# A change to a kernel

A Trainium2 kernel in Tile. Each change is traced through the code before it is run; then its result is given, and at the end why.

## The inputs

From the reference program:

~~~python
D_MODEL = 1024
BATCH = 1
SEQ = 1024
DEPTH = 1
DEC_BATCH = 8
DEC_SEQ = 1
PAST_LEN = 8192
PAGE_SIZE = 128
D_A = D_MODEL
CHUNK = 128
GW_A = 128
G_A = D_A // GW_A
D_B = D_MODEL
H_B = 16
BW_B = D_B // H_B
CONV_W = 4
C_RG = 8.0
EPS = 1e-6
SPLIT_SIZES = (D_A, D_A, D_A, D_B, D_B, D_MODEL, D_MODEL)
SPLIT_IDX = tuple(int(s) for s in np.cumsum(SPLIT_SIZES)[:-1])
D_IN = int(sum(SPLIT_SIZES))
kernel_name = "hybrid_gmlp_rglru_decoder_step"
_drawn_inputs = setup_inputs
def setup_inputs(seed: int = 0) -> dict:
    key = jax.random.key(seed)
    ks = jax.random.split(key, 24)
    f32 = jnp.float32
    n = lambda k, shape, s: jax.random.normal(k, shape, f32) * s
    a0 = jax.random.uniform(ks[19], (DEPTH, D_B), f32, 0.9, 0.999)
    p = a0 ** (1.0 / C_RG)
    lam = jnp.log(p) - jnp.log1p(-p)
    return {
        "x_prompt": n(ks[0], (BATCH, SEQ, D_MODEL), 1.0),
        "x_sample": n(ks[1], (DEC_BATCH, DEC_SEQ, D_MODEL), 1.0),
        "c_prompt": n(ks[2], (BATCH, D_MODEL), 1.0),
        "c_sample": n(ks[3], (DEC_BATCH, D_MODEL), 1.0),
        "state_rglru_h": n(ks[4], (DEPTH, DEC_BATCH, D_B), 0.5),
        "state_conv": n(ks[5], (DEPTH, DEC_BATCH, CONV_W - 1, D_B), 1.0),
        "w_ada": n(ks[6], (DEPTH, D_MODEL, 3 * D_MODEL), 0.5 * D_MODEL ** -0.5),
        "b_ada": n(ks[7], (DEPTH, 3 * D_MODEL), 0.01),
        "norm_g": 1.0 + n(ks[8], (DEPTH, D_MODEL), 0.05),
        "w_in": n(ks[9], (DEPTH, D_MODEL, D_IN), D_MODEL ** -0.5),
        "v_norm_g": 1.0 + n(ks[10], (DEPTH, D_A), 0.05),
        "w_s": n(ks[11], (DEPTH, G_A, CHUNK, CHUNK), CHUNK ** -0.5),
        "b_s": 1.0 + n(ks[12], (DEPTH, G_A, CHUNK), 0.1),
        "conv_w": n(ks[13], (DEPTH, CONV_W, D_B), CONV_W ** -0.5),
        "conv_b": n(ks[14], (DEPTH, D_B), 0.01),
        "w_rg_a": n(ks[15], (DEPTH, H_B, BW_B, BW_B), BW_B ** -0.5),
        "b_rg_a": n(ks[16], (DEPTH, D_B), 0.01),
        "w_rg_x": n(ks[17], (DEPTH, H_B, BW_B, BW_B), BW_B ** -0.5),
        "b_rg_x": n(ks[18], (DEPTH, D_B), 0.01),
        "lam": lam,
        "w_pa": n(ks[20], (DEPTH, D_A, D_MODEL), D_A ** -0.5),
        "w_pb": n(ks[21], (DEPTH, D_B, D_MODEL), D_B ** -0.5),
        "w_out": n(ks[22], (DEPTH, D_MODEL, D_MODEL), D_MODEL ** -0.5),
        "final_g": 1.0 + n(ks[23], (D_MODEL,), 0.05),
    }
def setup_inputs(seed=0):
    import zlib
    import numpy as np
    out = dict(_drawn_inputs(seed))
    spreads = {}
    factors = {'b_s': 4.782, 'b_rg_a': 31.678, 'b_rg_x': 8.0}
    for name, (base, spread) in spreads.items():
        noise = np.random.default_rng([zlib.crc32(name.encode()), seed]).standard_normal(out[name].shape)
        drawn = base * np.exp(spread * noise) if base else spread * noise
        out[name] = __import__('jax').numpy.asarray(drawn.astype(out[name].dtype))
    for name, factor in factors.items():
        out[name] = (out[name] * factor).astype(out[name].dtype)
    return out
~~~

## The kernel

This version passes the check below. Parts that the changes do not touch are left out, as marked.

~~~python
from contextlib import ExitStack
import concourse.bass as bass
import concourse.tile as tile
from concourse import mybir
from concourse.masks import make_identity
from concourse._compat import with_exitstack
F32 = mybir.dt.float32
F32R = mybir.dt.float32r
AF = mybir.ActivationFunctionType
ALU = mybir.AluOpType
P = 128
D = 1024
KT = D // P
NP = 1024
NS = 8
T = NP + NS
NT = NP // P
CH = T // 3
QW = T // 4
QP = NP // 4
HT = T // 2
HD = 512
NF = 2
EPS = 1e-6
EVAC_PRIO = 400
C_RG = 8.0
NSLOT = 36
O_U, O_V, O_GA, O_XB, O_GB, O_ZA, O_ZB = (i * D for i in range(7))
V_SH, V_SC, V_NG, V_CB, V_BE, V_BO, V_LAM, V_CW, V_END = 0, 8, 16, 24, 32, 40, 48, 56, 88
class InOrder:
    def __init__(self, tc, eng, on):
        self.tc, self.eng, self.on = tc, eng, on
    def __getattr__(self, name):
        f = getattr(self.eng, name)
        def call(*args, **kwargs):
            ins = f(*args, **kwargs)
            if self.on[0]:
                self.last = self.tc.keep_in_program_order(ins).ins
            return ins
        return call
@with_exitstack
# ... lines 42 to 75 left out
):
    nc = tc.nc
    in_order = [False]
    V, A, TE = (InOrder(tc, e, in_order) for e in (nc.vector, nc.scalar, nc.tensor))
    G, S = (InOrder(tc, e, in_order) for e in (nc.gpsimd, nc.sync))
    const = ctx.enter_context(tc.tile_pool(name="const", bufs=1))
    slots = ctx.enter_context(tc.tile_pool(name="slots", bufs=NSLOT))
    sml = ctx.enter_context(tc.tile_pool(name="sml", bufs=2))
    psp = [None]
    drm = ctx.enter_context(tc.tile_pool(name="drm", bufs=1, space=bass.MemoryType.DRAM))
    win = w_in[0]
    wada = w_ada[0]
    def ctile(shape, name, dt=F32):
        return const.tile(shape, dt, tag=name, name=name)
    def slot(name, shape=None, dt=F32):
        t = slots.tile([P, T], dt, tag="s", name=name)
        if shape is None:
            return t[:, 0:T]
        n = 1
        for d in shape[1:]:
            n *= d
        v = t[:, 0:n]
        if len(shape) == 3:
            v = v.rearrange("p (a b) -> p a b", a=shape[1])
        elif len(shape) == 4:
            v = v.rearrange("p (a b c) -> p a b c", a=shape[1], b=shape[2])
        return v
    def bank(name):
        if pairs_of_banks[0]:
            return pair_bank(name)[:, 0, :]
        return psp[0].tile([P, HD], F32, tag="ps", name=name)
    def pair_bank(name):
        return psp[0].tile([P, 2, HD], F32, tag="pp", name=name)
    phase = ExitStack()
    ctx.push(phase)
    pairs_of_banks = [False]
    aux, wst = [None], [None]
    def new_phase(bufs=8):
        phase.close()
        pairs_of_banks[0] = bufs == 4
        psp[0] = phase.enter_context(
            tc.tile_pool(
                name="psp", bufs=bufs, space=bass.MemoryType.PSUM, reuse_waits="tile"
            )
        )
        for pool, name in ((wst, "wst"), (aux, "aux")):
            pool[0] = phase.enter_context(tc.tile_pool(name=name, bufs=4, reuse_waits="tile"))
    new_phase()
    def half_tile(name):
        return aux[0].tile([P, HT], F32, tag="fk", name=name, bufs=5 if pairs_of_banks[0] else 3)
    def tok8(tt):
        return tt // 2 * QW + tt % 2 * P
    def tok(tt):
        return (tt % 4) // 2 * QW + tt % 2 * P
    def split(hi, lo, src, eng=None):
        A.activation(hi, src, AF.Copy)
        (eng or V).tensor_tensor(lo, src, hi.bitcast(F32), ALU.subtract)
    last_w = [None]
    def load_raw(name, shape, parts):
        raw = wst[0].tile(shape, F32, tag="raw", name=f"raw_{name}", bufs=4)
        for dst, src in parts(raw):
            last_w[0] = S.dma_start(out=dst, in_=src).ins
        return raw
    def load_split(name, shape, parts):
        raw = load_raw(name, shape, parts)
        hi = wst[0].tile(shape, F32R, tag="wf", name=f"hi_{name}", bufs=4)
        lo = wst[0].tile(shape, F32R, tag="wf", name=f"lo_{name}", bufs=4)
        split(hi[:], lo[:], raw[:])
        return hi, lo
    def load_w(name, w2d, col):
        return load_split(
            name,
            [P, KT, P],
            lambda r: [(r[:], w2d[:, col : col + P].rearrange("(k p) n -> p k n", p=P))],
        )
    def product(name, w, xs):
        hi, lo = w
        for c in range(3):
# ... lines 154 to 156 left out
            for k in range(KT):
                xh, xl = xs[k]
                for lhs, rhs in ((hi, xh), (hi, xl), (lo, xh)):
                    TE.matmul(
                        ps[:, :CH], lhs[:, k, :], rhs[:, sl], start=(n == 0), stop=(n == 3 * KT - 1)
                    )
# ... lines 163 to 169 left out
    def warm(n):
        for _ in range(n):
            TE.matmul(wup[:, 0:P], ident, ident, start=True, stop=True)
    pre_act = ctile([P, 2], "pre_act")
    A.activation(pre_act, nhalf, AF.Silu)
    def inv_rms(name, ss, rows, n):
        ms = sml.tile([P, 8], F32, tag="ms", name=f"ms_{name}", bufs=4)
        rs = sml.tile([P, 8], F32, tag="rs", name=f"rs_{name}", bufs=4)
        V.tensor_scalar(ms[:rows, :n], ss, 1.0 / D, EPS, ALU.mult, ALU.add)
        G.tensor_tensor(
            rs[:rows, :n], ms[:rows, :n], nhalf[:rows, 0:1].broadcast_to([rows, n]), ALU.pow
        )
        return rs[:rows, :n]
    crow = sml.tile([72, P], F32, tag="rows", name="crow", bufs=5)
    nc.sync.dma_start(out=crow[0:64, :], in_=c_sample.rearrange("b (k p) -> (b k) p", p=P))
    nc.sync.dma_start(out=crow[64:72, :], in_=c_prompt.rearrange("b (k p) -> (b k) p", p=P))
    def ada_parts(kt, half):
        rows = wada[half * HD : (half + 1) * HD]
        return lambda r: [
            (
                r[:, :, j * P : (j + 1) * P],
                rows[:, j * D + kt * P : j * D + (kt + 1) * P].rearrange("(k p) n -> p k n", p=P),
            )
            for j in range(2)
        ]
    def ada_raw(kt):
        out = []
        for q in range(2):
            if kt < 8:
                raw = slot(f"raw_ada{kt}_{q}", [P, 4, 2 * P])
            else:
                raw = wst[0].tile([P, 4, 2 * P], F32, tag="raw", name=f"raw_ada{kt}_{q}", bufs=4)
            for dst, src in ada_parts(kt, q)(raw):
                last_w[0] = nc.sync.dma_start(out=dst, in_=src).ins
            out.append(raw)
        return out
    adas = {}
    def ada_hi(kt, q):
        hi = wst[0].tile([P, 4, 2 * P], F32R, tag="wf", name=f"hi_ada{kt}_{q}", bufs=4)
        A.activation(hi[:], adar[kt][q][:], AF.Copy)
        adas[kt, q] = [hi]
    def ada_lo(kt, q):
        lo = wst[0].tile([P, 4, 2 * P], F32R, tag="wf", name=f"lo_ada{kt}_{q}", bufs=4)
        V.tensor_tensor(lo[:], adar[kt][q][:], adas[kt, q][0][:].bitcast(F32), ALU.subtract)
        adas[kt, q].append(lo)
    def ada_split(kt, q):
        ada_hi(kt, q)
        ada_lo(kt, q)
# ... lines 218 to 229 left out
    junk = ctile([P, D], "junk", mybir.dt.bfloat16)
    def x_src(tt):
        return x_prompt[0, tt * P : (tt + 1) * P, :] if tt < NT else x_sample[:, 0, :]
    xts = {}
    def x_load(tt):
        if tt in (6, 7):
            xt = aux[0].tile([P, D], F32, tag="x", name=f"x{tt}", bufs=2)
        else:
            xt = slot(f"x{tt}", [P, D])[0 : P if tt < NT else NS]
        xts[tt] = xt
        if tt in (6, 7):
            with tc.issue_after(last_w[0]):
                last_w[0] = nc.sync.dma_start(out=xt, in_=x_src(tt)).ins
        else:
            last_w[0] = nc.sync.dma_start(out=xt, in_=x_src(tt)).ins
    xrs = {}
    def x_sq(tt):
        rows = P if tt < NT else NS
        ss = xrs[tt] = sml.tile([P, 1], F32, tag="ssx", name=f"ssx{tt}", bufs=4)[:rows]
        A.activation(junk[:rows], xts[tt], AF.Square, accum_out=ss)
    def x_ms(tt):
        xrs[tt] = inv_rms(f"x{tt}", xrs[tt], P if tt < NT else NS, 1)
    def x_rms(tt):
        x_sq(tt)
        x_ms(tt)
    def x_scale(tt, eng):
        eng.tensor_scalar(xts[tt], xts[tt], xrs[tt], None, ALU.mult)
    vec = ctile([P, V_END], "vec")
    def vec_load(eng, parts):
        a = parts[0][0]
        e = parts[-1][0] + parts[-1][1].shape[0] // P
        vrow = sml.tile([e - a, P], F32, tag="rows", name=f"vrow{a}", bufs=5)
        for off, src in parts:
            if isinstance(src, tuple):
                c0 = src[2]
                with tc.issue_after(last_w[0]):
                    for q in range(2):
                        eng.dma_start(
                            out=vrow[off - a : off - a + KT, 64 * q : 64 * q + 64],
                            in_=src[q].rearrange("(k p) -> k p", p=P)[:, c0 : c0 + 64],
                        )
                continue
            n = src.shape[0] // P
            if eng is not G:
                with tc.issue_after(last_w[0]):
                    eng.dma_start(
                        out=vrow[off - a : off - a + n, :], in_=src.rearrange("(k p) -> k p", p=P)
                    )
                continue
            eng.dma_start(
                out=vrow[off - a : off - a + n, :], in_=src.rearrange("(k p) -> k p", p=P)
            )
        return vrow, a, e
    def vec_fin(vrow, a, e):
        ps = bank(f"vec{a}")
        TE.transpose(ps[:, 0 : e - a], vrow, ident[0 : e - a, 0 : e - a])
        A.activation(vec[:, a:e], ps[:, 0 : e - a], AF.Copy)
# ... lines 287 to 290 left out
    def wv_raw(kt):
        raw = wvr[kt] = wst[0].tile([P, 2, HD], F32, tag="raw", name=f"raw_wv{kt}", bufs=4)
        for half in range(2):
            c0 = O_V + half * HD
            last_w[0] = nc.sync.dma_start(
                out=raw[:, half], in_=win[kt * P : (kt + 1) * P, c0 : c0 + HD]
            ).ins
# ... lines 298 to 310 left out
        ps = adaps[kt]
# ... lines 312 to 320 left out
    def ada_full(kt, q):
        if q == 0:
            adaps[kt] = bank(f"ada{kt}")
        for k in range(4):
            TE.matmul(
                adaps[kt][0:9, 0 : 2 * P],
                scf[:, 4 * q + k, 0:9],
                adar[kt][q][:, k, :],
                start=(q == 0 and k == 0),
                stop=(q == 1 and k == 3),
            )
    ats = {}
    def ada_at(kt):
        ps = adaps[kt]
        at = ats[kt] = sml.tile([9, 2, P], F32, tag="at", name=f"at{kt}", bufs=1)
        atv = at[:].rearrange("p j n -> p (j n)")
        if kt < NF:
            A.activation(atv, ps[0:9, 0 : 2 * P], AF.Copy)
        else:
            A.activation(atv, ps[32:41, 0 : 2 * P], AF.Copy)
            V.tensor_tensor(atv, ps[0:9, 0 : 2 * P], atv, ALU.add)
    def ada_ss(kt):
        ps, at = adaps[kt], ats[kt]
# ... lines 344 to 356 left out
    def make_ht(kt, t0, n):
        ps = bank(f"ht{kt}_{t0}")
        for j in range(n):
            TE.transpose(ps[:, j * P : (j + 1) * P], xts[t0 + j][:, kt * P : (kt + 1) * P], ident)
        return ps, kt, t0, n
    def h_tile(kt, half):
        if (kt, half) not in h:
            h[kt, half] = slots.tile([P, 2, HT], F32R, tag="s", name=f"h{kt}_{half}")
        return h[kt, half]
    def runs(t0, n):
        if n == 4 and t0 % 4 == 0:
            return [(0, n)]
        out, a = [], t0
        while a < t0 + n:
            b = min(t0 + n, a // 2 * 2 + 2)
            out.append((a - t0, b - a))
            a = b
        return out
    def put_h(ps, kt, t0, n, mid=None, *args):
        a8, s8 = av[:, kt, 8:9], sv[:, kt, 8:9]
        hf = sml.tile([P, HD], F32, tag="hf", name=f"hf{kt}_{t0}", bufs=1)[:, 0 : n * P]
        parts = []
# ... lines 379 to 397 left out
    def make_h(kt, t0, n):
        put_h(*make_ht(kt, t0, n))
    def make_hs():
        ps = bank("hts")
# ... lines 402 to 426 left out
    def wv_hi(kt, half):
        t = slot(f"wv{kt}_{half}", [P, 2, HD], F32R)
        wv[kt, half] = (t[:, 0], t[:, 1])
        return t[:, 0], wvr[kt][:, half]
    def wv_lo(kt, half):
        hi, lo = wv[kt, half]
        V.tensor_tensor(lo, wvr[kt][:, half], hi.bitcast(F32), ALU.subtract)
    def wv_split(kt, half):
        A.activation(*wv_hi(kt, half), AF.Copy)
        wv_lo(kt, half)
    def tok_mm(ps, xhl, whl, k, rows, c0, sl, passes=(0, 1, 2)):
        xh, xl = xhl
        wh, wl = whl
        for j in passes:
            a, b = ((xh, wh), (xh, wl), (xl, wh))[j]
            TE.matmul(
                ps[0:rows, 0 : sl.stop - sl.start],
                a[:, c0 : c0 + rows],
                b[:, sl],
                start=(k == 0 and j == 0),
                stop=(k == KT - 1 and j == 2),
            )
    def packed_mm(ps, pk, whl, k, sl):
        for j, b in enumerate(whl):
            TE.matmul(
                ps[0:41, 0 : sl.stop - sl.start],
                pk[:, k, 0:41],
                b[:, sl],
                start=(k == 0 and j == 0),
                stop=(k == KT - 1 and j == 1),
            )
    def unpack(dst, ps, n):
        A.activation(dst, ps[32 : 32 + n, :], AF.Copy)
        V.tensor_tensor(dst, ps[0:n, :], dst, ALU.add)
    h0s = slice(0, HD)
    vps = {}
    def v_mm(kt, tts, half):
        for tt in tts:
            if (tt, half) not in vps:
                vps[tt, half] = bank(f"v{tt}_{half}")
        for j in range(3):
            for tt in tts:
                ht = h[kt, tt // 4]
                hx = (ht[:, 0], ht[:, 1])
                tok_mm(vps[tt, half], hx, wv[kt, half], kt, P, tok(tt), h0s, (j,))
# ... lines 472 to 532 left out
    for kt in range(2, KT):
# ... lines 534 to 566 left out
        v_mm(kt, (1, 2) if kt == 2 else (0, 1, 2), 1)
    in_order[0] = False
    vl1 = vec_load(
        nc.sync,
# ... lines 571 to 578 left out
    vec_fin(*vl1)
    ssv = ctile([P, NT, 2], "ssv")
    vd = drm.tile([NP, D], F32, tag="vd", name="vd")
    def v_evac(tt, half, ps):
        st = half_tile(f"vst{tt}_{half}")[:, 0:HD]
        V.tensor_copy(st, ps)
        A.activation(junk[:, 0:HD], ps, AF.Square, accum_out=ssv[:, tt, half : half + 1])
        nc.sync.dma_start(out=vd[tt * P : (tt + 1) * P, half * HD : (half + 1) * HD], in_=st)
    vsr = slot("vsr", [P, D])[0:NS]
    def v_tile(tt, half):
        ps = bank(f"v{tt}_{half}")
        for k in range(KT):
            if tt < NT:
                ht = h[k, tt // 4]
                tok_mm(ps, (ht[:, 0], ht[:, 1]), wv[k, half], k, P, tok(tt), h0s)
            else:
                packed_mm(ps, hsp, wv[k, half], k, h0s)
        if tt < NT:
            v_evac(tt, half, ps)
        else:
            unpack(vsr[:, half * HD : (half + 1) * HD], ps, NS)
    def ht3(k0):
        ps = bank(f"ht3_{k0}")
        for j in range(4):
            c0 = (k0 + j) * P
            TE.transpose(ps[:, j * P : (j + 1) * P], xts[3][:, c0 : c0 + P], ident)
        for j in range(4):
            put_h(ps[:, j * P : (j + 1) * P], k0 + j, 3, 1)
    x_load(8)
    for tt in range(3):
# ... lines 609 to 621 left out
    for tt in range(4, 8):
# ... lines 623 to 625 left out
    for tt in (4, 5, 6):
        v_tile(tt, 1)
    v_tile(8, 1)
    vss = ctile([P, 1], "vss")
    A.activation(junk[:NS], vsr, AF.Square, accum_out=vss[:NS])
    rvs = inv_rms("vs", vss[:NS], NS, 1)
    vgb = slot("vgb", [P, D])[0:NS]
    with tc.issue_after(last_w[0]):
        nc.sync.dma_start(out=vgb, in_=v_norm_g[0].partition_broadcast(NS))
    A.activation(vsr, vsr, AF.Copy, scale=rvs)
    V.tensor_tensor(vsr, vsr, vgb, ALU.mult)
    nc.sync.dma_start(out=chunk_v_sample[0, :, 0, :], in_=vsr)
    vst = ctile([P, KT, NS], "vst")
    vgc = ctile([P, KT], "vgc")
    w00 = ctile([P, KT], "w00")
    def spatial_consts():
        ones1 = sml.tile([1, P], F32, tag="rows", name="ones1", bufs=5)
        G.memset(ones1, 1.0)
        vgr = sml.tile([KT, P], F32, tag="rows", name="vgr", bufs=5)
        w0r = sml.tile([1, KT], F32, tag="w0r", name="w0r", bufs=1)
        with tc.issue_after(last_w[0]):
            nc.sync.dma_start(out=vgr, in_=v_norm_g[0].rearrange("(k p) -> k p", p=P))
            nc.sync.dma_start(out=w0r, in_=w_s[0, :, 0, 0:1].rearrange("g o -> o g"))
        pst = consts_pair[:, 0]
        TE.matmul(pst[:, 80 : 80 + KT], ones1, w0r, start=True, stop=True)
        for k in range(KT):
            TE.transpose(
                pst[:, k * NS : (k + 1) * NS], vsr[0:NS, k * P : (k + 1) * P], ident[0:NS, 0:NS]
            )
        TE.transpose(pst[:, 64 : 64 + KT], vgr, ident[0:KT, 0:KT])
        rg_transposes()
        A.activation(w00, pst[:, 80 : 80 + KT], AF.Copy)
        A.activation(vst, pst[:, 0:64].rearrange("p (k b) -> p k b", k=KT), AF.Copy)
        A.activation(vgc, pst[:, 64 : 64 + KT], AF.Copy)
    HF = {}
    def x_forms(kp):
        a11, a21 = h[kp, 0], h[kp, 1]
        a12, a22 = h[kp + 4, 0], h[kp + 4, 1]
        f1 = slots.tile([P, 2, HT], F32, tag="s", name=f"f1_{kp}")
        f2 = slots.tile([P, 2, HT], F32, tag="s", name=f"f2_{kp}")
        f3 = slots.tile([P, 2, HT], F32, tag="s", name=f"f3_{kp}")
        for dst, a in ((f1[:, 1], a21), (f2[:, 1], a22), (f1[:, 0], a11), (f2[:, 0], a12)):
            G.tensor_tensor(dst, a[:, 0].bitcast(F32), a[:, 1].bitcast(F32), ALU.add)
        def form(name, src):
            t = slots.tile([P, 2, HT], F32R, tag="s", name=f"{name}_{kp}")
            split(t[:, 0], t[:, 1], src)
            HF[name, kp] = t
        V.tensor_tensor(f3[:, 0], f1[:, 1], f2[:, 1], ALU.add)
        form("S1", f3[:, 0])
# ... lines 675 to 679 left out
        form("S4", f2[:, 0])
        HF["A11", kp], HF["A12", kp], HF["A22", kp] = a11, a12, a22
    ya, yb, mg = [], [], []
    sbs, xbs, scan_out = {}, {}, {}
    conv_out = {}
    def spill(tag):
        return [drm.tile([P, T], F32, tag=f"{tag}{m}", name=f"{tag}{m}") for m in range(KT)]
    yad, ybd, zad, zbd, mbd = (spill(n) for n in ("yad", "ybd", "zad", "zbd", "mbd"))
    NSPLIT = 4
    ybs = {
        (i, j): drm.tile([P, T], F32, tag=f"ybs{i}_{j}", name=f"ybs{i}_{j}")
# ... lines 691 to 693 left out
    ofm = ctile([P, 20, KT], "ofm")
    def q4(t):
        return t[:, 0:T].rearrange("p (q x) -> p q x", q=4)
    FORMS = ("p1", "p6", "p5", "p2", "p7", "p3", "p4")
    XOF = {"p1": "A11", "p6": "S2", "p5": "S1", "p2": "A12", "p7": "S3", "p3": "S4", "p4": "A22"}
# ... lines 699 to 706 left out
    def load_unit(u):
        kind, m = u
        out = []
        for j, off in enumerate(pairs[kind]):
            raw = wst[0].tile([P, 2, HD], F32, tag="raw", name=f"raw_{kind}{m}_{j}", bufs=4)
            c0 = off + m * P
            last_w[0] = S.dma_start(
                out=raw[:].rearrange("p a (k n) -> p (a k) n", n=P),
                in_=win[:, c0 : c0 + P].rearrange("(k p) n -> p k n", p=P),
            ).ins
            out.append(raw)
        wr[u] = out
    def sums(u, f):
        rx, ry = wr[u][0:2]
        first = u == units[0]
        if f == ("p4" if first else "p6"):
            t = wst[0].tile([P, 2, HD], F32, tag="wt", name=f"wt_{u[0]}{u[1]}", bufs=1)
# ... lines 724 to 735 left out
    def prep(u, f):
# ... lines 737 to 746 left out
        w = wst[0].tile([P, 2, HD], F32R, tag="wf", name=f"wf_{u[0]}{u[1]}{f}", bufs=3)
# ... lines 748 to 767 left out
    def h2(t):
        return t.rearrange("p (c x) -> p c x", c=2)
    FIRST = ("p1", "p4", "p2", "p6", "p5", "p7", "p3")
# ... lines 771 to 773 left out
    def ahead(n, step):
        if n < len(stages):
            step(*stages[n])
# ... lines 777 to 783 left out
        def copy_out(key, src):
            t[key] = half_tile(f"{key}_{name}")
            A.activation(h2(t[key][:]), src, AF.Copy)
# ... lines 787 to 820 left out
    t1s, t3s, zys, zxs = {}, {}, {}, {}
    def use_g(m):
        def use(which, half, src):
            sl = slice(half * HT, (half + 1) * HT)
            if which == "x":
                d = h2(t3s[m][:, sl])
                V.tensor_tensor(d, src, d, ALU.mult)
            else:
                if half == 1:
                    t1s[m] = slot(f"t1_{m}")
                return t1s[m][:, sl]
        return use
    def silu(t):
        A.activation(t, t, AF.Silu)
    def z_store(out, half, d):
        S.dma_start(out=out[:, half * HT : (half + 1) * HT], in_=d[:])
    def z_late(m, step):
        if step == 0:
            z_x(m, 0, zxs.pop(m))
            return
        for half, d in zys[m][step - 1 : step]:
            A.activation(d[:], d[:], AF.Sigmoid)
            later.append(lambda half=half, d=d: z_store(zbd[m], half, d))
    def use_z(m):
        zys[m] = []
        def use(which, half, src):
            if which == "y":
                zys[m].append((half, src))
                return src[:]
            if half == 0:
                zxs[m] = src
            else:
                z_x(m, 1, src)
        return use
    def z_x(m, half, src):
        d = half_tile(f"za{m}_{half}")
        A.activation(h2(d[:]), src, AF.Sigmoid)
        later.append(lambda: z_store(zad[m], half, d))
    def use_r(i):
        def use(which, half, src):
            if which == "x":
                if half == 0:
                    xbs[i] = slot(f"xb{i}", [P, NP + 3])
                    G.memset(xbs[i][:, 0:3], 0.0)
                c0 = 3 + half * HD
                A.activation(
                    xbs[i][:, c0 : c0 + HD].rearrange("p (c x) -> p c x", c=2),
                    src[:, :, 0:QP],
                    AF.Copy,
                )
                A.activation(
                    ofm[:, 12 + 4 * half : 16 + 4 * half, i].rearrange("p (c x) -> p c x", c=2),
                    src[:, :, QP:QW],
                    AF.Copy,
                )
# ... lines 876 to 881 left out
    def v_load(g):
        vg = slot(f"vg{g}", [P, NT, P])
        S.dma_start(
            out=vg,
            in_=vd[:, g * P : (g + 1) * P].rearrange("(n p) c -> p n c", p=P),
        )
        wsr = aux[0].tile([P, 2, P], F32, tag="c1", name=f"wsr{g}", bufs=2)
        S.dma_start(out=wsr[:, 0], in_=w_s[0, g])
        S.dma_start(out=wsr[:, 1], in_=b_s[0, g].partition_broadcast(P))
        vn[g] = {"v": vg, "w": wsr}
    def v_mask(g):
        wsr = vn[g]["w"]
        G.affine_select(
            out=wsr[:, 0],
            in_=wsr[:, 0],
            pattern=[[-1, P]],
            compare_op=ALU.is_ge,
            fill=0.0,
            base=0,
            channel_multiplier=1,
        )
    def v_scale(g):
        vg = vn[g]["v"]
        vf = vg
        V.tensor_tensor(
            vf,
            vf,
            rsv[:].rearrange("p (j o) -> p j o", o=1).broadcast_to([P, NT, P]),
            ALU.mult,
        )
    def v_hi(g):
        vnh = slot(f"vnh{g}", [P, NT, P], F32R)
        A.activation(vnh, vn[g]["v"], AF.Copy)
        vn[g]["h"] = vnh
    def v_lo(g):
        vg, vnh = vn[g]["v"], vn[g]["h"]
        vnl = vn[g]["l"] = slot(f"vnl{g}", [P, NT, P], F32R)
        V.tensor_tensor(vnl, vg, vnh.bitcast(F32), ALU.subtract)
    def v_wst(g):
        wsr = vn[g]["w"]
        ps = pair_bank(f"wst{g}")
        TE.transpose(ps[:, 0, 0:P], wsr[:, 0], ident)
        def fin():
            wsb = aux[0].tile([P, 2, P], F32R, tag="c2", name=f"wsb{g}", bufs=1)
            split(wsb[:, 0], wsb[:, 1], ps[:, 0, 0:P])
            vn[g]["b"] = wsb
        later.append(fin)
    def sp_mm(g):
        vnl, wsr, vnh, wsb = (vn[g][k] for k in "lwhb")
        bsb = wsr[:, 1]
        ps = pair_bank(f"sp{g}")
        for n in range(NT):
            d = ps[:, n // 4, n % 4 * P : (n % 4 + 1) * P]
            for j, (v, w) in enumerate(((vnh, 0), (vnh, 1), (vnl, 0))):
                TE.matmul(d, v[:, n, :], wsb[:, w, :], start=(j == 0), stop=(j == 2))
        def fin():
            t3 = t3s[g] = slot(f"t3_{g}")
            bv = bsb.rearrange("p (o t) -> p o t", o=1).broadcast_to([P, 2, P])
            for b in range(2):
                for q in range(2):
                    V.scalar_tensor_tensor(
                        q4(t3)[:, 2 * b + q, 0:QP].rearrange("p (j t) -> p j t", j=2),
                        ps[:, b, q * QP : (q + 1) * QP].rearrange("p (j t) -> p j t", j=2),
                        vgc[:, g : g + 1],
                        bv,
                        ALU.mult,
                        ALU.add,
                    )
            V.scalar_tensor_tensor(
                q4(t3)[:, :, QP:QW],
                vst[:, g, :].rearrange("p (q x) -> p q x", q=4),
                w00[:, g : g + 1],
                bsb[:, 0:1].rearrange("p (o t) -> p o t", o=1).broadcast_to([P, 4, 2]),
                ALU.mult,
                ALU.add,
            )
        later.append(fin)
    def y_a(g):
        V.tensor_tensor(t3s[g][:], t3s[g][:], t1s[g][:], ALU.mult)
        later.append(lambda: S.dma_start(out=yad[g], in_=t3s[g]))
    def col(off, i):
        return vec[:, off + i : off + i + 1]
    crg = ctile([P, KT], "crg")
    ncrg = ctile([P, KT], "ncrg")
    pre = ctile([P, KT, NS], "pre")
    sth = ctile([P, 256], "sth")
    h0v = sth[:, 0:64].rearrange("p (b k) -> p k b", b=NS)
    rgrows = []
    def load_rgconsts():
        strow = sml.tile([64, P], F32, tag="rows", name="strow", bufs=5)
        srow = [sml.tile([96, P], F32, tag="rows", name=f"srow{j}", bufs=5) for j in range(2)]
        scv = state_conv[0].rearrange("b w (k p) -> (b w k) p", p=P)
        with tc.issue_after(last_w[0]):
            nc.sync.dma_start(
                out=strow, in_=state_rglru_h[0].rearrange("b (k p) -> (b k) p", p=P)
            )
            for j in range(2):
                nc.sync.dma_start(out=srow[j], in_=scv[j * 96 : (j + 1) * 96, :])
            nc.sync.dma_start(out=conv_sample[0, :, 0:2, :], in_=state_conv[0, :, 1:3, :])
        rgrows.extend([strow, srow])
    def rg_transposes():
        strow, srow = rgrows
        pss = consts_pair[:, 1]
        TE.transpose(pss[:, 0:64], strow, ident[0:64, 0:64])
        for j in range(2):
            TE.transpose(pss[:, 64 + 96 * j : 160 + 96 * j], srow[j], ident[0:96, 0:96])
    def do_rgconsts():
        pss = consts_pair[:, 1]
        A.activation(sth, pss[:, 0:256], AF.Copy)
        stv = sth[:, 64:256].rearrange("p (b w k) -> p w k b", b=NS, w=3)
        def taps(off):
            return (
                vec[:, off : off + KT].rearrange("p (k o) -> p k o", o=1).broadcast_to([P, KT, NS])
            )
        V.tensor_tensor(pre, stv[:, 0], taps(V_CW), ALU.mult)
        for k in (1, 2):
            V.tensor_tensor(stv[:, k], stv[:, k], taps(V_CW + 8 * k), ALU.mult)
        V.tensor_tensor(pre, pre, taps(V_CB), ALU.add)
        for k in (1, 2):
            V.tensor_tensor(pre, pre, stv[:, k], ALU.add)
        lamv = vec[:, V_LAM : V_LAM + KT]
        le = ctile([P, KT], "le")
        A.activation(le, lamv, AF.Abs)
        A.activation(le, le, AF.Exp, scale=-1.0)
        l1 = ctile([P, KT], "l1")
        V.tensor_scalar(l1, le, 2.0, None, ALU.add)
        V.reciprocal(l1, l1)
        V.tensor_tensor(l1, l1, le, ALU.mult)
        l2 = ctile([P, KT], "l2")
        V.tensor_tensor(l2, l1, l1, ALU.mult)
        l3 = ctile([P, KT], "l3")
        V.tensor_scalar(l3, l2, 1.0 / 15, 1.0 / 13, ALU.mult, ALU.add)
        for n in (11, 9, 7, 5, 3, 1):
            V.tensor_tensor(l3, l3, l2, ALU.mult)
            V.tensor_scalar(l3, l3, 1.0 / n, None, ALU.add)
        V.tensor_tensor(l3, l3, l1, ALU.mult)
        V.tensor_scalar(l3, l3, 2.0, None, ALU.mult)
        V.tensor_scalar(l2, lamv, -1.0, 0.0, ALU.mult, ALU.max)
        V.tensor_tensor(l3, l3, l2, ALU.add)
        V.tensor_scalar(crg, l3, C_RG, None, ALU.mult)
        V.tensor_scalar(ncrg, l3, -C_RG, None, ALU.mult)
    rgw = {}
    def load_rg(i):
        t = rgw[i] = aux[0].tile([P, 4, 64], F32, tag="c1", name=f"rgw{i}", bufs=2)
        for wr_, order in ((w_rg_a, (0, 3)), (w_rg_x, (1, 2))):
            for hd, c in enumerate(order):
                for r in (0, 64):
                    S.dma_start(out=t[r : r + 64, c, :], in_=wr_[0, 2 * i + hd])
    def rg_split(i):
        bdt = aux[0].tile([P, 2, 2 * P], F32R, tag="c3", name=f"bdt{i}", bufs=1)
        split(bdt[:, 0], bdt[:, 1], rgw[i][:].rearrange("p c j -> p (c j)"))
        rgw[i] = [bdt[:, j].rearrange("p (g n) -> p g n", g=2) for j in range(2)]
    def conv(i, half, taps):
        if half == 0 and taps[0] == 0:
            conv_out[i] = [slot(f"xc{i}")]
        xx, xc = xbs[i], conv_out[i][0]
        c0 = half * HD
        d = xc[:, c0 : c0 + HD]
        for k in taps:
            x = xx[:, c0 + k : c0 + k + HD]
            if k == 0:
                A.activation(d, x, AF.Identity, bias=col(V_CB, i), scale=col(V_CW, i))
            else:
                V.scalar_tensor_tensor(d, x, col(V_CW + 8 * k, i), d, ALU.mult, ALU.add)
    def conv_s(i):
        xx, xc = xbs[i], conv_out[i][0]
        V.scalar_tensor_tensor(
            xc[:, NP:T], ofm[:, 12:20, i], col(V_CW + 24, i), pre[:, i, :], ALU.mult, ALU.add
        )
        V.tensor_copy(ofm[:, 1:4, i], xx[:, NP : NP + 3])
    def conv_split(i, hd):
        xc = conv_out[i][0]
        xt = slot(f"x{'eo'[hd]}{i}", dt=F32R)
        conv_out[i].append(xt)
        r, q = (slice(0, 64), slice(64, P))[:: 1 - 2 * hd]
        A.activation(xt[r], xc[r], AF.Copy)
        V.tensor_tensor(xt[q], xc[r], xt[r].bitcast(F32), ALU.subtract)
# ... lines 1059 to 1063 left out
        ps = pair_bank(f"rg{i}_{hd}_{c}")
# ... lines 1065 to 1074 left out
        def fin():
            to = slice(64 * hd, 64 * hd + 64)
            for g in range(2):
                rows = slice(64 * (g ^ hd), 64 * (g ^ hd) + 64)
                A.activation(
                    h2(gates[i][g][to, c * HT : (c + 1) * HT]),
                    ps[rows, :, 0:QW],
                    AF.Sigmoid,
                    bias=vec[rows, (V_BE, V_BO)[hd] + i : (V_BE, V_BO)[hd] + i + 1],
                )
# ... lines 1085 to 1114 left out
    def y_rnn(i):
        gr, th = scan_out[i, "g"], scan_out[i]
        g4 = q4(gr)
        V.tensor_tensor(
            g4[:, :, 0:QP], g4[:, :, 0:QP], th[:, 0:NP].rearrange("p (q x) -> p q x", q=4), ALU.mult
        )
        V.tensor_tensor(
            g4[:, :, QP:QW], g4[:, :, QP:QW], th[:, NP:T].rearrange("p (q x) -> p q x", q=4), ALU.mult
        )
        if NSPLIT <= i < KT - 1:
            later.append(lambda: S.dma_start(out=ybd[i], in_=gr))
    def y_hi(i):
        A.activation(scan_out[i][:].bitcast(F32R), scan_out[i, "g"], AF.Copy)
        S.dma_start(out=ybs[i, 0], in_=scan_out[i][:])
    def y_lo(i):
        gr = scan_out[i, "g"]
        V.tensor_tensor(gr[:].bitcast(F32R), gr, scan_out[i], ALU.subtract)
        S.dma_start(out=ybs[i, 1], in_=gr)
    def yb_load2(k):
        out = []
        for j in range(2):
            t = slot(f"yb{'hl'[j]}{k}", dt=F32R)
            G.dma_start(out=t, in_=ybs[k, j])
            out.append(t)
        yb.append(tuple(out))
    def do_states(_, w):
        pso = [bank(f"pso{j}") for j in range(2)]
        orow = [sml.tile([96, P], F32, tag="rows", name=f"orow{j}", bufs=5) for j in range(2)]
        ofv = ofm[:].rearrange("p q k -> p (q k)")
        for j, (a, n) in enumerate(((0, 96), (96, 64))):
            TE.transpose(pso[j][0:n, 0:P], ofv[:, a : a + n], ident)
            A.activation(orow[j][0:n, :], pso[j][0:n, 0:P], AF.Copy)
        for dst, a, n in (
            (h_prompt[0].rearrange("b (k p) -> (b k) p", p=P), 0, 8),
            (conv_prompt[0, 0].rearrange("w (k p) -> (w k) p", p=P), 8, 24),
            (h_sample[0].rearrange("b (k p) -> (b k) p", p=P), 32, 64),
        ):
            nc.sync.dma_start(out=dst, in_=orow[0][a : a + n, :])
        for b in range(NS):
            nc.sync.dma_start(
                out=conv_sample[0, b, 2].rearrange("(k p) -> k p", p=P),
                in_=orow[1][b * 8 : b * 8 + 8, :],
            )
    pg = []
    gts = {}
    def do_gate(k, w):
        if k == 0:
            pg.extend((bank("pg0"), bank("pg1")))
        for j, wj in enumerate(w):
            for half in range(2):
                TE.matmul(
# ... lines 1166 to 1171 left out
        if k == KT - 1:
            gsm = gts["s"] = slot("gsm", [P, D])[0:9]
            gbc = gts["p"] = slot("gbc", [P, D])
            grow = drm.tile([1, D], F32, tag="grow", name="grow")
# ... lines 1176 to 1182 left out
    def y_load(name, src, out, k):
        yr = slot(f"{name}r{k}")
        S.dma_start(out=yr, in_=src[k])
        out.append(yr)
    def y_split(name, out, k):
        yh, yl = slot(f"{name}h{k}", dt=F32R), slot(f"{name}l{k}", dt=F32R)
        split(yh, yl, out[k])
        out[k] = (yh, yl)
    def do_pb(m, w):
        sb = slot(f"sb{m}")
        with tc.issue_after(last_w[0]):
            nc.sync.dma_start(out=sb, in_=zbd[m])
        for ps, sl in product(f"pb{m}", w, yb):
            V.tensor_tensor(sb[:, sl], ps, sb[:, sl], ALU.mult)
        nc.sync.dma_start(out=mbd[m], in_=sb)
# ... lines 1198 to 1203 left out
        for ps, sl in product(f"pa{m}", w, ya):
# ... lines 1205 to 1236 left out
    def fetch_split():
# ... lines 1238 to 1244 left out
        else:
            hi, lo = (
                wst[0].tile([P, KT, P], F32R, tag="wf", name=f"{kind}{i}_{j}", bufs=4) for j in range(2)
# ... lines 1248 to 1251 left out
    new_phase(bufs=4)
    load_unit(units[0])
    v_tile(7, 1)
    for kp in range(3):
# ... lines 1256 to 1270 left out
    def do(f, *args):
        return lambda: f(*args)
    def at(t, f, *args):
        side.setdefault(t, []).append(do(f, *args))
    def silu_of(tiles, k):
        silu(tiles[k] if tiles is t1s else tiles[k, "g"])
    def recurrent(i):
        n = pos["R", i]
        at(n + 5, conv, i, 0, (0, 1))
        at(n + 6, conv, i, 0, (2, 3))
        at(n + 6, rg_split, i)
        at(n + 7, conv, i, 1, (0, 1, 2))
        at(n + 8, conv, i, 1, (3,))
        at(n + 8, conv_s, i)
        at(n + 8, conv_split, i, 0)
        at(n + 10, gate, i, 0, 0)
        at(n + 9, conv_split, i, 1)
        at(n + 11, gate, i, 0, 1)
        at(n + 12, gate, i, 1, 0)
        at(n + 13, gate, i, 1, 1)
        last = i + 1 == KT
        at(n + 15 + 4 * last, silu_of, scan_out, i)
        if i > 0:
            at(n + 15 + 4 * last, silu_of, t1s, i - 1)
            if not last:
                at(n + 17, y_a, i - 1)
        steps = ("tanh", "in", "exp", "sq", "mul", "sqrt", "gin", "scan", "end")
        last = i + 1 == KT
        when = (14, 15, 15, 16, 17, 17, 18, 19, 20) if last else (14, 15, 16, 17, 18, 18, 19, 20, 22)
        for t, step in zip(when, steps):
            at(n + t, chain, i, step)
        if not last:
            at(n + 23, y_rnn, i)
        if i < NSPLIT:
            at(n + 24, y_hi, i)
            at(n + 25, y_lo, i)
        if i + 1 < KT:
            at(n + 9, load_rg, i + 1)
    def spatial(g, n):
        at(n - 9, v_load, g)
        at(n - 7, v_mask, g)
        at(n - 7, v_wst, g)
        at(n - 7, v_scale, g)
        at(n - 6, v_hi, g)
        at(n - 5, v_lo, g)
        at(n - 3, sp_mm, g)
    for i in range(KT):
        recurrent(i)
        spatial(i, pos["G", i] + 5 * (i + 1 == KT))
        for step in range(3):
            at(pos["Z", i] + 5 + step, z_late, i, step)
    start = pos["G", KT - 1]
# ... lines 1323 to 1330 left out
    users = {"R": use_r, "Z": use_z, "G": use_g}
    for n, u in enumerate(units):
        if n == 1:
            in_order[0] = True
        if n + 1 < len(units):
            load_unit(units[n + 1])
# ... lines 1337 to 1351 left out
    def wo_load(k):
        raw = load_raw(f"wo{k}", [P, D], lambda r: [(r[:], w_out[0][k * P : (k + 1) * P, :])])
        hi, lo = slot(f"woh{k}", [P, D], F32R), slot(f"wol{k}", [P, D], F32R)
        split(hi[:], lo[:], raw[:])
        wo[k] = (hi, lo)
# ... lines 1357 to 1377 left out
    def y_dst(tt):
        return y_prompt[0, tt * P : (tt + 1) * P, :] if tt < NT else y_sample[:, 0, :]
    def halves(step):
        return [slice(c, c + step) for c in range(0, D, step)]
    xr, ssq = {}, {}
    def residual(tt, ps, sl, n):
        rows = P if tt < NT else NS
        if tt not in xr:
            xr[tt] = aux[0].tile([P, D], F32, tag="xr", name=f"xr{tt}", bufs=3)[0:rows]
            with tc.issue_after(last_w[0]):
                nc.sync.dma_start(out=xr[tt], in_=x_src(tt))
            ssq[tt] = sml.tile([P, 4], F32, tag="sso", name=f"sso{tt}", bufs=4)
# ... lines 1390 to 1406 left out
        else:
            ms = sml.tile([P, 1], F32, tag="ms", name=f"ms_o{tt}", bufs=4)[0:rows]
            rs = sml.tile([P, 1], F32, tag="rs", name=f"rs_o{tt}", bufs=4)[0:rows]
# ... lines 1410 to 1413 left out
    def finish(tt):
        rs = ssq[tt]
        c = 640
        V.tensor_scalar(xr[tt][:, 0:c], xr[tt][:, 0:c], rs, None, ALU.mult)
        A.activation(xr[tt][:, c:D], xr[tt][:, c:D], AF.Copy, scale=rs)
        for sl in (slice(0, c), slice(c, D)) if tt < NT else (slice(0, D),):
            nc.sync.dma_start(out=y_dst(tt)[:, sl], in_=xr[tt][:, sl])
# ... lines 1421 to 1424 left out
        for tt, half in first:
            tok_mm(po[tt, half], mg[k], wo[k], k, P, tok8(tt), hs[half])
    for tt, half in first:
# ... lines 1428 to 1436 left out
    for tt, n, sl in work:
        ps = bank(f"o{tt}_{n}")
# ... lines 1439 to 1446 left out
_INS = [
# ... lines 1448 to 1451 left out
_OUTS = [
# ... lines 1453 to 1455 left out
def kernel(**inputs):
# ... lines 1457 to 1461 left out
    for name in _INS:
        a = np.ascontiguousarray(inputs[name])
        arrays[f"in_{name}_dram"] = a
        args.append(
            nc.dram_tensor(
# ... lines 1467 to 1469 left out
    for i, shape in enumerate(_OUTS):
        args.append(nc.dram_tensor(f"out_{i}_dram", shape, F32, kind="ExternalOutput").ap())
# ... lines 1472 to 1476 left out
~~~

## The check

Each version is built for the chip and then run in the instruction-level simulator with its race detector on. The run must end, and the outputs must be finite and agree with the reference within bounds. A version can fail by a data race, a semaphore race, a deadlock, NaN or inf, wrong values, a read of memory that it has not written, or a refusal by the build. The simulator fills memory that was never written with NaN and refuses most reads of bytes that still belong to an earlier tile. Tile gives a tile its slot at its first write; tiles of one tag take their slots in the order in which the code first writes them, while other ready work may be reordered; a deadlock over slots is found when the kernel is built. The race detector takes semaphore waits and drains, with what follows from them, as order. Queue order serves between TensorE's matmuls and transposes, except in the row-tile case below; on another engine it does not order a compute instruction's write after an earlier compute instruction's read, whatever the distance. It also counts as data races, when nothing orders them, two engines on one PSUM bank and 32-partition quadrant, reads included; two matmuls from different row tiles of one tiling mode into one bank and quadrant; and two Pool instructions in which different Q7 cores both read or both write the same 16 partitions, the cores being counted from each operand's start partition. A wait on an engine's compute instruction covers its earlier compute instructions. Most reads of SBUF or PSUM bytes last written under another tensor's name are refused, padding included.

## Change 1, to the kernel above

~~~diff
--- before.py
+++ after.py
@@ -22,7 +22,6 @@
 HD = 512
 NF = 2
 EPS = 1e-6
-EVAC_PRIO = 400
 C_RG = 8.0
 NSLOT = 36
 O_U, O_V, O_GA, O_XB, O_GB, O_ZA, O_ZB = (i * D for i in range(7))
@@ -130,7 +129,7 @@
     def split(hi, lo, src, eng=None):
         A.activation(hi, src, AF.Copy)
         (eng or V).tensor_tensor(lo, src, hi.bitcast(F32), ALU.subtract)
-    last_w = [None]
+    last_w, last_a = [None], [None]
     def load_raw(name, shape, parts):
         raw = wst[0].tile(shape, F32, tag="raw", name=f"raw_{name}", bufs=4)
         for dst, src in parts(raw):
@@ -180,7 +179,7 @@
             rs[:rows, :n], ms[:rows, :n], nhalf[:rows, 0:1].broadcast_to([rows, n]), ALU.pow
         )
         return rs[:rows, :n]
-    crow = sml.tile([72, P], F32, tag="rows", name="crow", bufs=5)
+    crow = sml.tile([72, P], F32, tag="rows", name="crow", bufs=4)
     nc.sync.dma_start(out=crow[0:64, :], in_=c_sample.rearrange("b (k p) -> (b k) p", p=P))
     nc.sync.dma_start(out=crow[64:72, :], in_=c_prompt.rearrange("b (k p) -> (b k) p", p=P))
     def ada_parts(kt, half):
@@ -258,7 +257,7 @@
     def vec_load(eng, parts):
         a = parts[0][0]
         e = parts[-1][0] + parts[-1][1].shape[0] // P
-        vrow = sml.tile([e - a, P], F32, tag="rows", name=f"vrow{a}", bufs=5)
+        vrow = sml.tile([e - a, P], F32, tag="rows", name=f"vrow{a}", bufs=4)
         for off, src in parts:
             if isinstance(src, tuple):
                 c0 = src[2]
@@ -582,7 +581,9 @@
     def v_evac(tt, half, ps):
         st = half_tile(f"vst{tt}_{half}")[:, 0:HD]
         V.tensor_copy(st, ps)
-        A.activation(junk[:, 0:HD], ps, AF.Square, accum_out=ssv[:, tt, half : half + 1])
+        last_a[0] = A.activation(
+            junk[:, 0:HD], ps, AF.Square, accum_out=ssv[:, tt, half : half + 1]
+        ).ins
         nc.sync.dma_start(out=vd[tt * P : (tt + 1) * P, half * HD : (half + 1) * HD], in_=st)
     vsr = slot("vsr", [P, D])[0:NS]
     def v_tile(tt, half):
@@ -639,10 +640,10 @@
     vgc = ctile([P, KT], "vgc")
     w00 = ctile([P, KT], "w00")
     def spatial_consts():
-        ones1 = sml.tile([1, P], F32, tag="rows", name="ones1", bufs=5)
+        vgo = sml.tile([33, P], F32, tag="rows", name="vgo", bufs=4)
+        vgr, ones1 = vgo[0:KT], vgo[32:33]
         G.memset(ones1, 1.0)
-        vgr = sml.tile([KT, P], F32, tag="rows", name="vgr", bufs=5)
-        w0r = sml.tile([1, KT], F32, tag="w0r", name="w0r", bufs=1)
+        w0r = sml.tile([33, KT], F32, tag="w0r", name="w0r", bufs=1)[32:33]
         with tc.issue_after(last_w[0]):
             nc.sync.dma_start(out=vgr, in_=v_norm_g[0].rearrange("(k p) -> k p", p=P))
             nc.sync.dma_start(out=w0r, in_=w_s[0, :, 0, 0:1].rearrange("g o -> o g"))
@@ -665,7 +666,9 @@
         f2 = slots.tile([P, 2, HT], F32, tag="s", name=f"f2_{kp}")
         f3 = slots.tile([P, 2, HT], F32, tag="s", name=f"f3_{kp}")
         for dst, a in ((f1[:, 1], a21), (f2[:, 1], a22), (f1[:, 0], a11), (f2[:, 0], a12)):
-            G.tensor_tensor(dst, a[:, 0].bitcast(F32), a[:, 1].bitcast(F32), ALU.add)
+            (G if kp < 3 else V).tensor_tensor(
+                dst, a[:, 0].bitcast(F32), a[:, 1].bitcast(F32), ALU.add
+            )
         def form(name, src):
             t = slots.tile([P, 2, HT], F32R, tag="s", name=f"{name}_{kp}")
             split(t[:, 0], t[:, 1], src)
@@ -885,9 +888,10 @@
             out=vg,
             in_=vd[:, g * P : (g + 1) * P].rearrange("(n p) c -> p n c", p=P),
         )
-        wsr = aux[0].tile([P, 2, P], F32, tag="c1", name=f"wsr{g}", bufs=2)
+        wsr = aux[0].tile([P, 3, P], F32, tag="c1", name=f"wsr{g}", bufs=2)
         S.dma_start(out=wsr[:, 0], in_=w_s[0, g])
-        S.dma_start(out=wsr[:, 1], in_=b_s[0, g].partition_broadcast(P))
+        for j in (1, 2):
+            S.dma_start(out=wsr[:, j], in_=b_s[0, g].partition_broadcast(P))
         vn[g] = {"v": vg, "w": wsr}
     def v_mask(g):
         wsr = vn[g]["w"]
@@ -926,35 +930,35 @@
             split(wsb[:, 0], wsb[:, 1], ps[:, 0, 0:P])
             vn[g]["b"] = wsb
         later.append(fin)
-    def sp_mm(g):
+    def sp_mm(g, pr):
         vnl, wsr, vnh, wsb = (vn[g][k] for k in "lwhb")
-        bsb = wsr[:, 1]
-        ps = pair_bank(f"sp{g}")
-        for n in range(NT):
-            d = ps[:, n // 4, n % 4 * P : (n % 4 + 1) * P]
-            for j, (v, w) in enumerate(((vnh, 0), (vnh, 1), (vnl, 0))):
-                TE.matmul(d, v[:, n, :], wsb[:, w, :], start=(j == 0), stop=(j == 2))
+        wcat = wsb[:].rearrange("p a t -> p (a t)")
+        ps = pair_bank(f"sp{g}_{pr}")
+        for b in range(2):
+            parts = ps[:, b, :].rearrange("p (a j t) -> p j a t", a=2, j=2)
+            for j in range(2):
+                n = pr * 4 + b * 2 + j
+                TE.matmul(parts[:, j], vnh[:, n, :], wcat, start=True, stop=False)
+                TE.matmul(parts[:, j, 1], vnl[:, n, :], wsb[:, 0, :], start=False, stop=True)
         def fin():
-            t3 = t3s[g] = slot(f"t3_{g}")
-            bv = bsb.rearrange("p (o t) -> p o t", o=1).broadcast_to([P, 2, P])
-            for b in range(2):
-                for q in range(2):
-                    V.scalar_tensor_tensor(
-                        q4(t3)[:, 2 * b + q, 0:QP].rearrange("p (j t) -> p j t", j=2),
-                        ps[:, b, q * QP : (q + 1) * QP].rearrange("p (j t) -> p j t", j=2),
-                        vgc[:, g : g + 1],
-                        bv,
-                        ALU.mult,
-                        ALU.add,
-                    )
-            V.scalar_tensor_tensor(
-                q4(t3)[:, :, QP:QW],
-                vst[:, g, :].rearrange("p (q x) -> p q x", q=4),
-                w00[:, g : g + 1],
-                bsb[:, 0:1].rearrange("p (o t) -> p o t", o=1).broadcast_to([P, 4, 2]),
-                ALU.mult,
-                ALU.add,
-            )
+            bsb = wsr[:, 1:3]
+            if pr == 0:
+                t3s[g] = slot(f"t3_{g}")
+            t3 = t3s[g]
+            bv = bsb.rearrange("p (o q) t -> p o (q t)", o=1).broadcast_to([P, 2, QP])
+            tv = q4(t3)[:, 2 * pr : 2 * pr + 2, 0:QP]
+            vg = vgc[:, g : g + 1]
+            V.scalar_tensor_tensor(tv, ps[:, :, QP : 2 * QP], vg, bv, ALU.mult, ALU.add)
+            V.scalar_tensor_tensor(tv, ps[:, :, 0:QP], vg, tv, ALU.mult, ALU.add)
+            if pr == 0:
+                V.scalar_tensor_tensor(
+                    q4(t3)[:, :, QP:QW],
+                    vst[:, g, :].rearrange("p (q x) -> p q x", q=4),
+                    w00[:, g : g + 1],
+                    bsb[:, 0, 0:1].rearrange("p (o t) -> p o t", o=1).broadcast_to([P, 4, 2]),
+                    ALU.mult,
+                    ALU.add,
+                )
         later.append(fin)
     def y_a(g):
         V.tensor_tensor(t3s[g][:], t3s[g][:], t1s[g][:], ALU.mult)
@@ -968,8 +972,8 @@
     h0v = sth[:, 0:64].rearrange("p (b k) -> p k b", b=NS)
     rgrows = []
     def load_rgconsts():
-        strow = sml.tile([64, P], F32, tag="rows", name="strow", bufs=5)
-        srow = [sml.tile([96, P], F32, tag="rows", name=f"srow{j}", bufs=5) for j in range(2)]
+        strow = sml.tile([64, P], F32, tag="rows", name="strow", bufs=4)
+        srow = [sml.tile([96, P], F32, tag="rows", name=f"srow{j}", bufs=4) for j in range(2)]
         scv = state_conv[0].rearrange("b w (k p) -> (b w k) p", p=P)
         with tc.issue_after(last_w[0]):
             nc.sync.dma_start(
@@ -1001,7 +1005,8 @@
             V.tensor_tensor(pre, pre, stv[:, k], ALU.add)
         lamv = vec[:, V_LAM : V_LAM + KT]
         le = ctile([P, KT], "le")
-        A.activation(le, lamv, AF.Abs)
+        with tc.issue_after(last_a[0]):
+            A.activation(le, lamv, AF.Abs)
         A.activation(le, le, AF.Exp, scale=-1.0)
         l1 = ctile([P, KT], "l1")
         V.tensor_scalar(l1, le, 2.0, None, ALU.add)
@@ -1139,7 +1144,7 @@
         yb.append(tuple(out))
     def do_states(_, w):
         pso = [bank(f"pso{j}") for j in range(2)]
-        orow = [sml.tile([96, P], F32, tag="rows", name=f"orow{j}", bufs=5) for j in range(2)]
+        orow = [sml.tile([96, P], F32, tag="rows", name=f"orow{j}", bufs=4) for j in range(2)]
         ofv = ofm[:].rearrange("p q k -> p (q k)")
         for j, (a, n) in enumerate(((0, 96), (96, 64))):
             TE.transpose(pso[j][0:n, 0:P], ofv[:, a : a + n], ident)
@@ -1313,7 +1318,8 @@
         at(n - 7, v_scale, g)
         at(n - 6, v_hi, g)
         at(n - 5, v_lo, g)
-        at(n - 3, sp_mm, g)
+        at(n - 4, sp_mm, g, 0)
+        at(n - 3, sp_mm, g, 1)
     for i in range(KT):
         recurrent(i)
         spatial(i, pos["G", i] + 5 * (i + 1 == KT))
~~~

### Trace

1. Hunks in order.
- `EVAC_PRIO` removed; `last_a` added.
- Tag "rows" in `sml`: `bufs` 5 to 4 at `crow`, `vrow`, `vgo`, `strow`, `srow`, `orow`.
- `v_evac`: records the Square activation in `last_a`.
- `spatial_consts`: `vgr` (partitions 0 to 7) and `ones1` (partition 32) share the tile `vgo`; `w0r` moves to partition 32.
- `x_forms`: the adds go to VectorE when kp = 3.
- `v_load`: `wsr` grows to [P, 3, P], tag "c1", `b_s` loaded twice.
- `sp_mm(g, pr)`: new matmul layout in a PSUM pair (tag "pp"), new `fin`.
- `do_rgconsts`: Abs issued after `last_a[0]`.
- `spatial`: `sp_mm` at n-4 (pr 0) and n-3 (pr 1).

2. Names. No printed line uses `EVAC_PRIO`; `evac` and `unit` are partly left out. `last_a[0]` is set by every `v_evac`, including the one in `v_tile(7, 1)`. The call of `do_rgconsts` is left out. The edge is a queue-order edge between two ScalarE instructions with no shared data, and the Square needs nothing from the Abs, so it forms no cycle.

3. Do four "rows" slots suffice? `strow`, `srow0` and `srow1` are read only in `rg_transposes()`, which `spatial_consts` calls after it allocates `vgo`. Live together before: `strow`, two `srow`, `ones1`, `vgr` = 5. Now: `strow`, two `srow`, `vgo` = 4, equal to `bufs=4`. The `vrow` of `vl1` is released by `vec_fin(*vl1)` earlier. The early `crow` and `vrow` lifetimes lie in lines left out. `orow` needs 2. The printed count fits.

4. `TE.matmul(pst[:, 80 : 80 + KT], ones1, w0r, ...)`: lhsT [1, 128] and rhs [1, 8] both start at partition 32, so K = 1, row position 32, output from partition 0. The Trainium skill, "TensorE: Matmul & The Clock Gate", says the tile's row comes from the operands' start partition, with 0, 32, 64, 96 allowed: legal. Writers before the read: `G.memset(ones1, 1.0)` and the DMA into `w0r`. `vgr` is filled by its DMA on other partitions; `vgo[8:32]` is never read.

5. Is there a bank conflict across row tiles? The next TensorE instructions are `TE.transpose(pst[:, k * NS : (k + 1) * NS], vsr[0:NS, ...], ident[0:NS, 0:NS])`, k = 0 to 7, then the transpose of `vgr` into `pst[:, 64:72]`. All write the bank `pst = consts_pair[:, 0]`.
- Matmul: K = 1 at row 32, output columns 80 to 87 on 128 partitions, quadrants 0 to 3.
- Transpose k = 0: in [8, 128] at partition 0, K = 8, row 0, output [128, 8], columns 0 to 7, quadrants 0 to 3.
- k = 4 writes columns 32 to 39, k = 7 columns 56 to 63, same rows and quadrants.
Both contract over at most 32 rows and give 128 output partitions, so both fit the same 32-row, 128-column tiling, in row tiles 1 and 0. Before the change both sat in row tile 0, where queue order served. The Trainium skill, "PSUM — Partial Sum Buffer", says different row tiles cannot access one bank at the same time, software must synchronise them, and disjoint columns do not help. Does a wait order them? The transposes wait on VectorE's `V.tensor_tensor(vsr, vsr, vgb, ALU.mult)` and on the `vgr` DMA; the matmul waits on the memset and the `w0r` DMA. None of these follows from a TensorE write to `pst`. The readers `A.activation(w00, ...)`, `vst`, `vgc` are traced after `rg_transposes()`, behind all ten writes, so no other engine stands between. Tile gives two TensorE instructions on one PSUM tile queue order only. No printed line separates them, and the check counts such a pair as a data race.

6. `x_forms`, kp = 3: VectorE adds two SBUF inputs, both from partition 0, written by `put_h` and `make_hs` as before. Legal operands, same quadrant.

7. `wsr`: 3 × 128 × 4 = 1536 B against 1024 B, two slots, +1024 B. "rows" drops one 512 B slot. Net growth is about 512 B per partition; the total cannot be formed. Planes 1 and 2 are both written by the DMA loop before `fin` reads them.

8. `sp_mm` values. The column is a·256 + j·128 + t.
- pr 0, b 0, j 0 (n = 0): `parts[:, 0]` covers columns 0–127 and 256–383; start clears the bank's bits, writes hi·wh and hi·wl, and sets bits there. `parts[:, 0, 1]` (256–383) accumulates lo·wh.
- j 1 (n = 1): start clears the bits again, data stays; n = 0 is already complete. It writes 128–255 and 384–511, then accumulates on 384–511.
- pr 1, b 1, j 1 (n = 7): second bank of the second pair, same pattern.
Moving size 256, within one bank. All 512 columns are written. The output is a [P, 2, 128] view with step 256 against a flat 256-column `wcat`; whether the builder accepts that is not stated, and the Trainium skill speaks of strided matmul outputs as slower and as setting bits on addressed columns.

9. `fin`. `tv = q4(t3)[:, 2pr : 2pr+2, 0:256]`: quarter 2pr+b gets chunks 4pr+2b and 4pr+2b+1, as in the old mapping (quarter q holds chunks 2q, 2q+1). First op: (hi·wl + lo·wh)·vg + b_s; second adds hi·wh·vg in place. One PSUM tensor input each. `bv` is b_s twice, 256 wide, broadcast over b. Sample columns are written once at pr 0. The sum matches the old one.

10. Schedule. `v_lo` at n-5 precedes `sp_mm` at n-4. `vn[g]["b"]` comes from the deferred `fin` of `v_wst` at n-7; when `later` is drained is left out. One more "pp" tile per group rotates through 4 slots, and `t3` takes its slot one step earlier out of 36. Whether that closes a slot cycle depends on `unit`, left out; no printed line shows one.

11. Weighing. Values trace correct. The slot count of step 3 fits. A refusal (strided matmul output, space) or a slot deadlock would come first at build, but nothing printed establishes either. The pair in step 5 is present on every schedule, since any order of the ten writes leaves two row tiles on one bank without a wait. The forecast is a data race on `pst` in `spatial_consts`; a pass would need an order between them that the printed code does not give.

Verdict before the run: it fails with a data race (chance of passing: 22 in 100).

### Result

The version failed with a data race.

~~~text
PsumBankConflict: PSUM bank conflict (core 0): PE WRITE(consts_1515) and the earlier PE WRITE(consts_1515) both use PSUM bank 4, partitions 0-31, and nothing orders them: the earlier instruction is PE instruction #626 and engine PE is only synchronized with PE instructions through #583. PSUM collision: two Tensor Engine matmuls from different row tiles (stationary operands at SBUF partitions 32 and 0, tiling mode 32x128) write the same PSUM bank quadrant (partitions 0-127 and 0-127) without ordering. The PE array runs different row tiles of one tiling mode concurrently; on trn2 this is NRT error 1004 (PSUM_COLLISION) at 4 or more fp32 columns per matmul and silently wrong sums at 1-2 columns.
Prior Instruction I-1521 :  PE Matmult wait:S[DMAHW7_49]>=160 out=[dt.float32@consts_1515_set+80:[[1024, 128], [1, 8]]] in=[dt.float32@w0r_1518_set+256:[[8, 1], [1, 8]], dt.float32@vgo_1516_set+4096:[[128, 1], [1, 128]]] start_tensor_calc=True stop_tensor_calc=True tile_size=(32, 128) tile_position=(32, 0) 
Current Instruction I-1522 :  PE Matmult wait:S[DVE_49]>=184 out=[dt.float32@consts_1515_set:[[1024, 128], [1, 8]]] in=[dt.float32@ident_75_set:[[128, 8], [1, 8]], dt.float32@vsr_813_set:[[1032, 8], [1, 128]]] start_tensor_calc=True stop_tensor_calc=True is_transpose=True tile_size=(32, 128) tile_position=(0, 0) 
~~~

## Trying a fix

Step 5 found it: I-1521 is the `ones1` × `w0r` matmul at row 32 into `pst[:, 80:88]`, I-1522 the first `vsr` transpose at row 0, both on PSUM bank 4. Partition 32 for `ones1` and `w0r` set it off; a repair must return both to row 0 without a fifth "rows" slot.

~~~diff
--- before.py
+++ after.py
@@ -641,13 +641,14 @@
     w00 = ctile([P, KT], "w00")
     def spatial_consts():
-        vgo = sml.tile([33, P], F32, tag="rows", name="vgo", bufs=4)
-        vgr, ones1 = vgo[0:KT], vgo[32:33]
+        vgo = sml.tile([KT, P], F32, tag="rows", name="vgo", bufs=4)
+        vgr, ones1 = vgo[0:KT], vgo[0:1]
         G.memset(ones1, 1.0)
-        w0r = sml.tile([33, KT], F32, tag="w0r", name="w0r", bufs=1)[32:33]
+        w0r = sml.tile([1, KT], F32, tag="w0r", name="w0r", bufs=1)
         with tc.issue_after(last_w[0]):
-            nc.sync.dma_start(out=vgr, in_=v_norm_g[0].rearrange("(k p) -> k p", p=P))
             nc.sync.dma_start(out=w0r, in_=w_s[0, :, 0, 0:1].rearrange("g o -> o g"))
         pst = consts_pair[:, 0]
         TE.matmul(pst[:, 80 : 80 + KT], ones1, w0r, start=True, stop=True)
+        with tc.issue_after(last_w[0]):
+            nc.sync.dma_start(out=vgr, in_=v_norm_g[0].rearrange("(k p) -> k p", p=P))
         for k in range(KT):
             TE.transpose(
~~~

All ten writes of `pst` now come from row tile 0, where queue order serves. `vgr` reuses the bytes of `ones1`: its DMA is traced after the matmul, so Tile makes it wait for that read, and the `vgr` transpose waits for the DMA. The four "rows" slots and the space per partition stay. The new wait points forward in the code, so no cycle is expected. The remaining risk is a later fault, perhaps in the new `sp_mm`, whose values traced correct. Chance of passing: 86 in 100.

The patched version passed the check.

The run confirms the cure in the simulator; the patched version was not run on a chip. It gives up one overlap: the `vgr` load waits for the matmul that reads `ones1`, while the shared slot stays. The cause's "a repair must return both to row 0" is too strong: another free bank, or a wait between the two writes, would also serve.

## Why change 1 failed

The rule is in the Trainium skill, "PSUM — Partial Sum Buffer": different row tiles may not access one bank at once, and software must order them. In the original kernel both operands started at partition 0, so the same lines shared one row tile, where queue order serves. On a chip the pair is a real fault if the two overlap: message and skill page agree on error 1004 at 4 or more fp32 columns, and each writes 8.

The trace in hindsight. Step 5 decided it and holds. The message prints one wait on a DMA and one on VectorE; neither orders the two writes. The failing version got past the build, which settles the doubts of steps 3, 7, 8 and 10: four "rows" slots, space, the strided matmul output and a slot cycle. The patched version keeps `sp_mm` unchanged, so the values of steps 8 and 9 and the `later` timing of step 10 hold in the simulator. Steps 2, 3 and 10 rested on left-out lines and said so; step 6 named `put_h` and `make_hs` as writers from partly left-out code.

To carry over. When a change moves the operands of a matmul that uses only some of the array's rows to another start partition, list the TensorE writes into the same PSUM bank and quadrant and compare their row tiles; where they differ within one tiling mode, queue order no longer serves, even on disjoint columns, and a wait or an explicit drain must order the two, unless one write moves to another bank or quadrant, both return to one row tile, or the two no longer share a tiling mode.
